# A change to a kernel

A Trainium2 kernel in raw Bass. Each change is traced through the code before it is run; then its result is given, and at the end why.

## The inputs

From the reference program:

~~~python
D_MODEL = 2048
BATCH = 1
SEQ = 512
DEPTH = 1
DEC_BATCH = 8
DEC_SEQ = 4
PAST_LEN = 1024
PAGE_SIZE = 128
N_HEADS = 8
N_KV_HEADS = 2
GQA = N_HEADS // N_KV_HEADS
HEAD_DIM = 128
ATTN_W = N_HEADS * HEAD_DIM
KV_W = N_KV_HEADS * HEAD_DIM
GATE_COLS = 3 * N_HEADS
BLOCK_CMP = 32
STRIDE_CMP = 16
CMP_HID = 256
SEL_BLOCK = 64
TOP_N = 16
WINDOW = 512
Q_BLOCK = 128
CONV_CH = D_MODEL - ATTN_W
CONV_W = 31
IN_COLS = ATTN_W + 6 * KV_W + GATE_COLS + 2 * CONV_CH
D_FF = 5632
FFN_CONV_W = 3
N_MEM = 256
MEM_HEADS = 4
MEM_HEAD_DIM = 128
MEM_W = MEM_HEADS * MEM_HEAD_DIM
ATTN_SCALE = HEAD_DIM ** -0.5
MEM_SCALE = MEM_HEAD_DIM ** -0.5
EPS = 1e-6
kernel_name = 'hymba_nsa_conformer_step'
~~~

The reference program's inputs, by name, type and shape:

~~~text
x_prompt: float32 [1, 512, 2048]
x_sample: float32 [8, 4, 2048]
cache_k_cmp: float32 [1, 80, 128, 2, 128]
cache_v_cmp: float32 [1, 80, 128, 2, 128]
cache_k_sel: float32 [1, 80, 128, 2, 128]
cache_v_sel: float32 [1, 80, 128, 2, 128]
cache_k_win: float32 [1, 8, 512, 2, 128]
cache_v_win: float32 [1, 8, 512, 2, 128]
state_conv: float32 [1, 8, 30, 1024]
state_ffn_conv: float32 [1, 8, 2, 5632]
cache_mem_k: float32 [1, 8, 256, 4, 128]
cache_mem_v: float32 [1, 8, 256, 4, 128]
page_table: int32 [8, 8]
mem_prompt: float32 [1, 256, 2048]
norm_mix_g: float32 [1, 2048]
w_in: float32 [1, 2048, 4632]
b_gate: float32 [1, 24]
cmp_k_pe: float32 [1, 32, 128]
cmp_k_w1: float32 [1, 4096, 256]
cmp_k_b1: float32 [1, 256]
cmp_k_w2: float32 [1, 256, 128]
cmp_v_pe: float32 [1, 32, 128]
cmp_v_w1: float32 [1, 4096, 256]
cmp_v_b1: float32 [1, 256]
cmp_v_w2: float32 [1, 256, 128]
conv_w: float32 [1, 31, 1024]
conv_b: float32 [1, 1024]
conv_ln_g: float32 [1, 1024]
conv_ln_b: float32 [1, 1024]
grp_norm_attn_g: float32 [1, 1024]
grp_norm_conv_g: float32 [1, 1024]
w_out: float32 [1, 2048, 2048]
norm_mem_g: float32 [1, 2048]
mem_norm_g: float32 [1, 2048]
w_mq: float32 [1, 2048, 512]
w_mk: float32 [1, 2048, 512]
w_mv: float32 [1, 2048, 512]
w_mo: float32 [1, 512, 2048]
norm_ffn_g: float32 [1, 2048]
w_ffn_gate: float32 [1, 2048, 5632]
w_ffn_up: float32 [1, 2048, 5632]
ffn_conv_w: float32 [1, 3, 5632]
ffn_conv_b: float32 [1, 5632]
w_ffn_down: float32 [1, 5632, 2048]
norm_final_g: float32 [2048]
~~~

## The kernel

This version passes the check below. Parts that the changes do not touch are left out, as marked.

~~~python
from contextlib import ExitStack
import numpy as np
import concourse.bass as bass
from concourse import mybir
F32 = mybir.dt.float32
I32 = mybir.dt.int32
ALU = mybir.AluOpType
ACT = mybir.ActivationFunctionType
AX_X = mybir.AxisListType.X
ds = bass.ds
P = 128
D = 2048
KT = D // P
SEQ = 512
NB, NT = 8, 4
SAMP = NB * NT
TOK = SEQ + SAMP
HALF = TOK // 2
QB = SEQ // P
HEADS, KV, GQA, DH = 8, 2, 4, 128
ATT = HEADS * DH
KVW = KV * DH
GATES = 3 * HEADS
CCH = D - ATT
CT = CCH // P
# ... lines 26 to 34 left out
BLK, STR, HID = 32, 16, 256
# ... lines 36 to 47 left out
T_Q, T_KC, T_VC, T_KS, T_VS, T_KW, T_VW = 0, 8, 10, 12, 14, 16, 18
N_QKV = 20
# ... lines 50 to 52 left out
PRODUCTS = 7
# ... lines 54 to 80 left out
    def __init__(self, eng, sem, base=0):
        self.eng, self.sem, self.n = eng, sem, base
# ... lines 83 to 90 left out
def hybrid_step(nc, A, O):
    _, CONST_AT, _ = constants()
    NCONST = max(b for _, b in CONST_AT.values())
    with ExitStack() as ctx:
        def sb(name, shape, dt=F32):
            return ctx.enter_context(nc.sbuf_tensor(name, shape, dt))
        def sem(name):
            return ctx.enter_context(nc.semaphore(name))
        XR = sb("xT_region_b", [P, 2 * KT * TOK + 32])
        XT = XR[:, 0:KT * TOK].rearrange("p (a b) -> p a b", a=KT)
        RB = XR[:, KT * TOK + 32:]
        SPILL = nc.dram_tensor("residual_spill", (P, KT * TOK), F32, kind="Internal").ap()
        RC = sb("region_c", [P, N_QKV * TOK])
        RF = sb("region_f", [P, KT * TOK])
        RING = sb("weight_ring", [P, 4, 2048])
        VT = sb("v_tok", [P, 5, 4, DH])
        CST = sb("consts", [P, NCONST])
        ONES = sb("ones", [P, P])
        CONVP = sb("convp", [P, CT, 35])
# ... lines 110 to 122 left out
        PS = ctx.enter_context(nc.psum_tensor("ps", [P, 8, 512], F32))
# ... lines 124 to 132 left out
        def flat(t, off, *shape, rows=P):
            n = int(np.prod(shape))
            v = t[0:rows, off:off + n]
            names = "abcd"[:len(shape)]
            if len(shape) == 1:
                return v
            return v.rearrange(f"p ({' '.join(names)}) -> p {' '.join(names)}", **dict(zip(names, shape)))
# ... lines 140 to 143 left out
        HTL = flat(RB, 0, KT, TOK)
        C = flat(RC, 0, N_QKV, TOK)
        MIX = flat(RF, 0, KT, TOK)
# ... lines 147 to 163 left out
        KX = [[(flat(XR, 0, STR - 1, 2, WIDE), 0, STR - 1), (flat(RF, 1536, 1, 2, WIDE), STR - 1, STR)],
              [(flat(XR, STR * 2 * WIDE, STR, 2, PAIRS), 0, STR)]]
        def kx_at(half, l):
            rows, l0, _ = KX[half][l >= STR - 1 and half == 0]
            return rows[:, l - l0]
        EXA = EX[:, :, :].rearrange("p a b -> p (a b)")
        SUMR = [EXA[:, HID * s:HID * (s + 1)] for s in range(3)]
# ... lines 171 to 178 left out
        VC = flat(RF, 0, 2 * SEG, DH)
        VCP = flat(RF, 2048, KV, DH)
        PGS = [flat(RF, 2304 + 1024 * s, 4, KVW) for s in range(2)]
# ... lines 182 to 187 left out
        s_gain = [sem("gained_by_act"), sem("gained_by_dve")]
        s_xsq = sem("first_squares_ready")
# ... lines 190 to 194 left out
        s_slab = [sem(f"slab_loaded{j}") for j in range(4)]
        s_used = [sem(f"slab_used{j}") for j in range(4)]
        s_ps = [sem(f"psum_pair_read{j}") for j in range(4)]
        s_tr = sem("transposed")
# ... lines 199 to 211 left out
        s_sg = sem("glu_sigmoid")
        s_u = sem("glu_gated")
        s_cv = sem("conv_tile_done")
        s_cvl = sem("conv_own")
        s_mu = sem("ln_centered")
# ... lines 217 to 222 stand in the diff
        jobs, total = {}, 0
        for name, n in (("x", 20), ("vec", 1), ("conv", 1), ("state", 4), ("cmpp", 1),
                        ("gate", 1), ("ucap", 4), ("gsmp", 1), ("kvtok", 10), ("pages", 12), ("kvlast", 5), ("cmp", 60), ("attn", 48),
                        ("s_cmp", 4), ("s_win", 2 * NB), ("s_sel", 4 * NB), ("s_p", 8), ("s_o", 4),
                        ("memr", 8), ("memk", 2), ("mp", 8), ("ms", 2 * NB), ("msp", 1),
# ... lines 228 to 230 left out
        def end_of(name):
            names = list(jobs)
            k = names.index(name)
            return jobs[names[k + 1]] if k + 1 < len(names) else total
        def turned(eng, upto):
            for p in range(2):
# ... lines 237 to 243 stand in the diff
            ffn_plan.append((f0, n, g, g + n))
            g += n + 8
            f0 += n
        FFN_PAIRS = g
        OUT_TICKS = 4 * OUT_PAIRS
        FFN_TICKS = OUT_TICKS + sum(7 * n + 32 for n in FFN_CHUNKS)
        NRM, c = {}, 0
        for k, (name, n) in enumerate((("mix", 0), ("lnmu", 8), ("lnvar", 8), ("gconv", 8), ("gattn", 8),
                                       ("mem", 0), ("ffn", 0))):
            NRM[name] = (k, c, n)
            c += n
        ROOTS = {n: k - (k > 1) for n, (k, _, _) in NRM.items()}
        HBASE, c = {}, 0
        for name, n in (("mix", 16), ("gconv", 8), ("gattn", 8), ("mem", 16), ("ffn", 16)):
# ... lines 258 to 266 left out
        for p_ in range(4):
            for l in range(STR):
                if l % 2 == 0 and p_ < 3:
                    PAGE_AT[8 * p_ + 8 + l // 2] = c
                    c += 2
                if l == 3 and p_:
                    W2_AT[p_ - 1] = c
# ... lines 274 to 279 stand in the diff
        def kv_stored(kk):
            return 16 * sum(kv_stores(j) for j in range(kk) if j % 3 == kk % 3)
        SQ = [EX[:, k, 0:TOK] for k in range(2)]
        def bank(k):
            return PS[:, 6 + k % 2, :]
        def x_bank(k):
            return PS[:, (k - jobs["x"]) % 8, :]
        def x_job(k):
            tt, m = divmod(k - jobs["x"], 4)
# ... lines 289 to 293 left out
        def conv_job(k):
            return [(CONVP[:, :, :].rearrange("p a b -> p (a b)"), bank(k)[:, 0:CT * 35])]
# ... lines 296 to 302 left out
        def kvtok_job(k):
            kk = k - jobs["kvtok"] if k < end_of("kvtok") else 10 + k - jobs["kvlast"]
            m, tt = divmod(kk, 5)
            n = P if tt < 4 else SAMP
            src = bank(k).rearrange("p (a d) -> p a d", a=4)
            out = [(KVR[kk % 3][0:n], src[0:n])]
            if m:
                out.append((VT[0:n, tt, 2 * m - 2:2 * m, :], src[0:n, 2:4]))
            return out
        def gsmp_job(k):
            return [(GSMP[:, :, :].rearrange("p k j -> p (k j)"), bank(k)[:, 0:6])]
# ... lines 314 to 320 stand in the diff
            return [(UR[which][0:n, m * 512:m * 512 + 512], bank(k)[0:n, :])]
        def page_job(step, kv):
            b, pg4 = divmod(step % 8, 2)
            at = (b * KV + kv) * (CHUNKS // 2) + pg4 * 16
            src = bank(PAGE_AT[step] + kv).rearrange("p (m e l) -> p l e m", e=2, l=STR)
            return [(rows[:, :, :, at:at + 16], src[:, l0:l1]) for rows, l0, l1 in KX[step // 8 % 2]]
        def w2_job(p_, n):
            kind, half = divmod(p_, 2)
# ... lines 329 to 336 left out
        PBUF = [flat(RB, 4352 * s, GQA, 1055) for s in range(2)] + [flat(XR, 0, GQA, 1055)]
# ... lines 338 to 344 left out
        def attn_pieces(u):
            kv, qb = UNITS[u]
            out = [(j * P, P, VT[:, j, 2 + kv, :]) for j in range(qb + 1)]
            out += [(512 + j * P, P, VT[:, j, kv, :]) for j in range(qb + 1)]
# ... lines 349 to 368 left out
        s_sp = sem("residual_spilled")
# ... lines 370 to 452 left out
        EXF = EX[:, :, :].rearrange("p a b -> p (a b)")
        X1, U2, U3, U4 = EXF[:, 40:312], EXF[:, 312:584], EXF[:, 860:1132], EXF[:, 1132:1404]
# ... lines 455 to 572 left out
        def _(sp):
# ... lines 574 to 582 left out
            def glu_slabs(i, first=0, end=4):
                for j in range(first, end):
                    if type(i) is not int:
                        sp.wait_ge(s_used[j], i + SGR["glu"])
                    col = i * 256 + (GLU + (j // 2) * P + (j % 2) * CCH)
                    sp.dma_start(RING[:, j, :].rearrange("p (t n) -> p t n", t=KT),
                                 w_tiles(w_in)[:, :, ds(col, P)]).then_inc(s_slab[j], 16)
# ... lines 590 to 606 left out
            sp.dma_start(SPILL, XR[:, 0:KT * TOK]).then_inc(s_sp, 16)
            with sp.Fori(1, 4) as i:
                glu_slabs(i)
            with sp.Fori(0, 5) as i:
                for j in range(4):
                    sp.wait_ge(s_used[j], i + SGR["qkv"])
                    sp.dma_start(RING[:, j, :].rearrange("p (t n) -> p t n", t=KT),
                                 w_tiles(w_in)[:, :, ds(i * 512 + j * P, P)]).then_inc(s_slab[j], 16)
            sp.wait_ge(s_ptb, 16)
            turned(sp, end_of("gsmp"))
            sp.wait_ge(s_cv, CT)
            sp.wait_ge(s_gm, 1)
            def w1_slab(kind, j):
                sp.wait_ge(s_used[j], SGR["w1k"] + kind)
                w1 = A[f"cmp_{'kv'[kind]}_w1"][0].rearrange("(l p) f -> p l f", p=P)
                sp.dma_start(RING[:, j, :].rearrange("p (l f) -> p l f", l=8), w1[:, 8 * j:8 * j + 8, :]).then_inc(s_slab[j], 16)
# ... lines 623 to 672 left out
            with sp.Fori(0, 3) as i:
                for k in range(2):
                    for j in range(2):
                        sp.wait_ge(s_prod, i * (2 * PRODUCTS) + (PRODUCTS * k + (4, 7)[j]))
                        load_out(k, j, ds(i * 512 + (512 + k * 256), 256))
            sp.wait_ge(s_prod, PRODUCTS * OUT_PAIRS)
            for k, n in enumerate(("w_mk", "w_mv")):
                for j in range(4):
                    sp.wait_ge(s_used[j], SGR["mk"] + k)
                    sp.dma_start(RING[:, j, :].rearrange("p (t n) -> p t n", t=4),
                                 w_tiles(A[n][0])[:, 4 * j:4 * j + 4, :]).then_inc(s_slab[j], 16)
            for j in range(4):
                sp.wait_ge(s_used[j], SGR["mq"])
                sp.dma_start(RING[:, j, :].rearrange("p (t n) -> p t n", t=KT),
                             w_tiles(A["w_mq"][0])[:, :, j * P:(j + 1) * P]).then_inc(s_slab[j], 16)
            for j in range(4):
                sp.wait_ge(s_used[j], SGR["mo"])
                sp.dma_start(RING[:, j, :].rearrange("p (t n) -> p t n", t=4),
                             w_tiles(A["w_mo"][0])[:, :, j * 512:(j + 1) * 512]).then_inc(s_slab[j], 16)
            for j in range(4):
                sp.wait_ge(s_used[j], SGR["mo"])
# ... lines 694 to 707 left out
            for f0, n, gu, gd in ffn_plan:
                def load_gate_up(i, f0=f0, gu=gu):
                    for k in range(2):
                        for j in range(2):
                            if type(i) is int:
                                if k == 0 and j == 0:
                                    for r in range(4):
                                        sp.wait_ge(s_used[r], SGR["ffn"])
                            else:
                                sp.wait_ge(s_prod, i * (2 * PRODUCTS) + (PRODUCTS * (gu + k - 2) + (4, 7)[j]))
# ... lines 718 to 721 left out
                with sp.Fori(0, 4) as i:
                    for k in range(2):
                        for j in range(2):
                            sp.wait_ge(s_prod, i * (2 * PRODUCTS) + (PRODUCTS * (gd + k - 2) + (4, 7)[j]))
# ... lines 726 to 734 left out
        def _(pe):
# ... lines 736 to 746 left out
            def groups(n, sg, pg, kts, width, rhs):
                def group(i):
                    for j in range(4):
                        pe.wait_ge(s_slab[j], i * 16 + 16 * (sg + 1))
                        if type(i) is not int:
                            pe.wait_ge(s_ps[j], i + pg)
                        w = RING[:, j, 0:kts * P].rearrange("p (t n) -> p t n", t=kts)
                        tile(j, kts, lambda kt: w[:, kt, :], rhs).then_inc(s_used[j], 1)
                steps(pe, n, group, peel=pg == 0)
            def norm_sum(name, src=None, at=0):
                _, base, n = NRM[name]
# ... lines 758 to 772 left out
            def strassen(i, q, k, lo, hi, sums, ready, ws, clear=None):
                m = lo.shape[1]
                again = type(i) is not int or q >= 2
                def quad(n):
                    pe.wait_ge(s_quad, i * (2 * PRODUCTS) + (PRODUCTS * (q - 1) + n))
# ... lines 778 to 854 left out
            def gate_products():
                pe.wait_ge(s_wg, 48)
                pe.wait_ge(s_ps[1], 1)
# ... lines 858 to 862 left out
            def first_group():
                for j in range(4):
                    pe.wait_ge(s_slab[j], 16)
# ... lines 866 to 870 left out
                    for kt in range(KT):
                        if j == 0:
                            pe.wait_ge(s_gain[kt % 2], kt // 2 + 1)
                        if j == 2:
                            pe.wait_ge(s_h, kt + 1)
                        for h in range(2):
                            mm = pe.matmul(PS[:, 2 * j + h, 0:HALF], w[:, kt, :], HTL[:, kt, h * HALF:(h + 1) * HALF],
# ... lines 878 to 880 left out
                    mm.then_inc(s_used[j], 1)
                    if j == 0:
# ... lines 883 to 885 left out
                        for h in range(2):
                            mm = pe.matmul(PS[:, 4 + h, 0:HALF], ONES[:, :], SG[:, h * HALF:(h + 1) * HALF], start=True, stop=True)
                        mm.then_inc(s_xss, 1)
                gate_products()
            def glu_group(i):
                for j in range(4):
                    pe.wait_ge(s_slab[j], i * 16 + 16)
                    pe.wait_ge(s_ps[j], i)
                    if j == 1:
                        pe.wait_ge(s_gs, 1)
                    w = RING[:, j, 0:KT * P].rearrange("p (t n) -> p t n", t=KT)
                    tile(j, KT, lambda kt: w[:, kt, :], hrhs(HTL)).then_inc(s_used[j], 1)
# ... lines 898 to 908 left out
            def beside_qkv(g):
                if g == 0:
                    k = jobs["gate"]
                    tr_bank(k)
                    for tt in range(5):
                        n = P if tt < 4 else SAMP
# ... lines 915 to 921 stand in the diff
                            tr_bank(k)
                            for a in range(4):
                                src = UC[:, 4 * m + a, 0:PREV] if which == 0 else UC[:, 4 * m + a, PREV:PREV + SAMP]
                                n = PREV if which == 0 else SAMP
                                ins = turn(bank(k)[0:n, a * P:(a + 1) * P], src)
                            ins.then_inc(s_tr, 1)
                    turned(pe, end_of("gate"))
                    k = jobs["gsmp"]
                    tr_bank(k)
                    for r in range(GQA):
                        gsrc = GTOK[0:SAMP, 4, :].rearrange("p (k g j) -> p k g j", k=KV, g=GQA)[:, :, r, :]
# ... lines 933 to 939 stand in the diff
                if g >= 3:
                    for tt in range(5):
                        n = P if tt < 4 else SAMP
                        m = g - 3
                        k = kv_at(5 * m + tt)
                        tr_bank(k)
                        for a in range(4):
                            ins = turn(bank(k)[0:n, a * P:(a + 1) * P], C[:, T_KC + 4 * m + a, tt * P:tt * P + n])
                        ins.then_inc(s_tr, 1)
                if g == 3:
                    turned(pe, jobs["kvtok"] + 5)
                    norm_sum("gconv", at=6)
            def bank_clear(g):
                if g == 0:
                    turned(pe, end_of("gate"))
                if g == 1:
                    pe.wait_ge(s_mu, 1)
                if g == 2 or g == 3:
# ... lines 958 to 973 stand in the diff
                        page_turn(2 * j + 1)
            pe.wait_ge(s_ps[3], PGR["out"])
            beside_qkv(5)
            def second_layer(p_):
                kind, half = divmod(p_, 2)
# ... lines 979 to 999 left out
            for j in range(3):
                pe.wait_ge(s_ps[j], PGR["out"])
# ... lines 1002 to 1004 left out
            w1 = RING[:, :, :].rearrange("p a (l f) -> p (a l) f", l=8)
            for p_ in range(4):
                kind, half = divmod(p_, 2)
                later = NEXT if half else NEXTW
                for l in range(STR):
                    g = p_ * STR + l
                    for j in (l // 8, 2 + l // 8):
                        pe.wait_ge(s_slab[j], 16 * (SGR["w1k"] + kind + 1))
                    pe.wait_ge(s_fir, g + 1)
                    first, last = l == 0, l == STR - 1
                    for f in range(HT):
                        c = slice(f * P, (f + 1) * P)
                        for r in ((0, 1, 2), (2, 1, 0))[f]:
                            if p_ and first:
                                pe.wait_ge(*((s_my, 2 * p_ - 1 + f), (s_yy, 4 * p_ - 3 + 2 * f), (s_yy, 4 * p_ - 2 + 2 * f))[r])
                            lhs = (SUMR[g % 3][:, c], w1[:, l, c], w1[:, STR + l, c])[r]
                            rhs = (kx_at(half, l)[:, 1, :], kx_at(half, l)[:, 0, :], DIFR[g % 3][:, 0:later])[r]
                            mm = pe.matmul(PS[:, 3 * f + r, 0:rhs.shape[1]], lhs, rhs, start=first, stop=last)
                            if f and r and half and l % 8 == 7:
                                mm.then_inc(s_used[l // 8 + 2 * (r - 1)], 1)
# ... lines 1025 to 1030 left out
            def scores(u):
# ... lines 1032 to 1040 left out
                for h in range(GQA):
# ... lines 1042 to 1046 left out
                    pe.matmul(PS[:, 2 * (s % 2) + 1, 0:n], q, C[:, T_KS + kv, 0:n], start=True, stop=True).then_inc(s_sc, 1)
# ... lines 1048 to 1076 left out
            for kv in range(KV):
# ... lines 1078 to 1081 left out
                pe.matmul(PS[:, kv, 96:128], QA[:, kv, :], C[:, T_KW + kv, SEQ:TOK], start=True, stop=True).then_inc(s_s1, 1)
# ... lines 1083 to 1172 left out
            pe.wait_ge(s_quad, PRODUCTS * OUT_PAIRS)
# ... lines 1174 to 1182 left out
            for kind in range(2):
                for j in range(4):
                    pe.wait_ge(s_slab[j], 16 * (SGR["mk"] + kind + 1))
# ... lines 1186 to 1191 left out
                    mm.then_inc(s_used[j], 1)
# ... lines 1193 to 1204 left out
            pe.wait_ge(s_h, HBASE["ffn"])
            turned(pe, end_of("memk"))
            pe.wait_ge(s_mke, 2)
            groups(1, SGR["mq"], PGR["mq"], KT, P, hrhs(HTL))
            for j in range(4):
                pe.wait_ge(s_ps[j], PGR["mo"])
# ... lines 1211 to 1275 left out
            for m in range(4):
                pe.wait_ge(s_slab[m], 16 * (SGR["mo"] + 1))
                w = RING[:, m, :].rearrange("p (t n) -> p t n", t=4)
                for j in range(4):
                    pe.wait_ge(s_ps[j], PGR["mo"] + m)
                    tile(j, MH, lambda kt: w[:, kt, j * P:(j + 1) * P], hrhs(QM)).then_inc(s_used[m] if j == 3 else s_mop, 1)
            pe.wait_ge(s_ps[0], PGR["ffn"])
# ... lines 1283 to 1289 left out
            pe.wait_ge(s_ps[3], PGR["ffn"])
# ... lines 1291 to 1297 left out
            for j in range(1, 3):
                pe.wait_ge(s_ps[j], PGR["ffn"])
            h_ready = [(s_h, HBASE["ffn"] + 8), (s_h, HBASE["ffn"] + 16), (s_tsum, 2), (s_tsum, 3), (s_tsum, 1), (s_tsum, 4)]
            for f0, n, gu, gd in ffn_plan:
# ... lines 1302 to 1313 left out
                for i in range(4):
# ... lines 1315 to 1317 left out
                    pe.wait_ge(s_quad, PRODUCTS * (gd + 2 * i + 1))
# ... lines 1319 to 1321 left out
                    first, end, _ = late_turned(i)
# ... lines 1323 to 1333 left out
            pe.wait_ge(s_quad, PRODUCTS * FFN_PAIRS)
# ... lines 1335 to 1345 left out
        def _(act):
# ... lines 1347 to 1352 left out
            def turned_tiles(name, job):
                for k in range(jobs[name], end_of(name)):
                    turned_tile(k, job)
            def first_product(i, q, k):
                act.wait_ge(s_prod, i * (2 * PRODUCTS) + (PRODUCTS * q + 1))
                if type(i) is not int or q:
                    act.wait_ge(s_quad, i * (2 * PRODUCTS) + (PRODUCTS * (q - 1) + 2))
                act.activation(X1, prod(k, 0), ACT.Copy).then_inc(s_part, 1)
            def squares(name, src, ready, pair=0):
                _, base, n = NRM[name]
                for kt in range(n):
                    ready(kt)
                    if base + kt >= 2:
                        act.wait_ge(s_ss, base + kt - 1)
                    act.activation(SQ[(base + kt) % 2], src(kt), ACT.Square).then_inc(s_sq, 1)
                act.wait_ge(s_ss, base + n)
                if ROOTS[name]:
                    act.wait_ge(s_rs, ROOTS[name])
                act.activation(halves(SG[:, :]), PAIR[pair], ACT.Sqrt, bias=cst("eps"), scale=1.0 / (n * P)).then_inc(s_rt, 1)
# ... lines 1372 to 1379 left out
            def late_root(which, pair):
                act.wait_ge(s_nss, which + 1)
                act.activation(halves(SG[:, :]), PAIR[pair], ACT.Sqrt, bias=cst("eps"), scale=1.0 / D).then_inc(s_rt, 1)
            turned_tiles("x", x_job)
            turned_tiles("vec", vec_job)
            act.wait_ge(s_tr, end_of("vec"))
            turned(act, end_of("vec"))
            for kt in range(0, KT, 2):
                act.activation(HTL[:, kt, :], XT[:, kt, :], ACT.Copy, scale=VEC[:, kt, 0:1]).then_inc(s_gain[0], 1)
            for kt in range(KT):
                if kt >= 3:
                    act.wait_ge(s_xad, kt - 2)
                act.activation(SQ[kt % 2] if kt else SG[:, :], XT[:, kt, :], ACT.Square).then_inc(s_xsq, 1)
            turned_tiles("conv", conv_job)
            turned_tiles("state", state_job)
            turned_tiles("cmpp", cmpp_job)
            act.wait_ge(s_const, 16)
            act.wait_ge(s_xss, 1)
            act.activation(halves(SG[:, :]), PAIR[2], ACT.Sqrt, bias=cst("eps"), scale=1.0 / D).then_inc(s_rt, 1)
            act.wait_ge(s_g0, 1)
            act.activation(SG[:, :], SG[:, :], ACT.Sigmoid).then_inc(s_sg, 1)
            act.wait_ge(s_used[3], 1)
            act.wait_ge(s_u, 1)
# ... lines 1403 to 1405 left out
            act.activation(halves(GT), PS[0:GATES, 2:4, 0:HALF], ACT.Sigmoid, bias=BG[:, :]).then_inc(s_gs, 1)
            def glu_gate(i):
                for t in range(2):
                    act.wait_ge(s_used[2 * t + 1], i + 1)
                    act.wait_ge(s_u, i * 2 + t)
# ... lines 1411 to 1413 left out
            def turned_rows(m):
                for kk in range(5 * m, 5 * m + 5):
                    k = kv_at(kk)
                    if k % 2 == 0 and kk >= 3:
                        act.wait_ge(s_kst[kk % 3], kv_stored(kk))
                    turned_tile(k, kvtok_job)
            def pages_turned(step):
# ... lines 1421 to 1453 stand in the diff
                    for r in range(3):
                        act.wait_ge(s_kst[r], kv_stored(15 + r))
                for n in range(W2N[p_]):
                    turned_tile(W2_AT[p_] + n, lambda k: w2_job(p_, n))
            act.wait_ge(s_h, HBASE["gattn"])
            for step in (6, 7):
                pages_turned(step)
            for p_ in range(4):
                kind, half = divmod(p_, 2)
# ... lines 1463 to 1469 left out
                for f in range(HT):
                    act.activation(HOD[f][:, 0:width], PS[:, 3 * f, 0:width], ACT.Copy).then_inc(s_my, 1)
                if p_:
                    act.wait_ge(s_tr, W2_AT[p_ - 1] + W2N[p_ - 1])
                for f in range(HT):
# ... lines 1475 to 1477 left out
                    for dst, segs, n, at in ((HIDS, SEG, CHUNKS // 2, 0), (HIDP, KV, SEQ // STR // 2, 1)):
                        if dst is HIDP and half:
                            continue
                        out = dst[:, f, :].rearrange("p (s n) -> p s n", s=segs)
                        src = HEV[f][:, at * PAIRS:at * PAIRS + segs * n].rearrange("p (s n) -> p s n", s=segs)
                        act.activation(out[:, :, 0:2 * n - 1:2], src, ACT.Gelu_apprx_tanh, bias=BIAS[:, f:f + 1])
                        src = HOD[f][:, at * PAIRS:at * PAIRS + segs * n].rearrange("p (s n) -> p s n", s=segs)
                        ins = act.activation(out[:, :, 1:2 * n - 1:2], src[:, :, 0:n - 1], ACT.Gelu_apprx_tanh, bias=BIAS[:, f:f + 1])
                ins.then_inc(s_ge, 1)
            outputs(3)
            for u in range(10):
                if u >= 2:
# ... lines 1490 to 1496 left out
                    act.activation(C[:, kv * GQA:(kv + 1) * GQA, qb * P:(qb + 1) * P],
                                   PS[:, 5, :].rearrange("p (g q) -> p g q", g=GQA), ACT.Copy).then_inc(s_ov, 1)
# ... lines 1499 to 1559 left out
            act.activation(MRT, MSQ, ACT.Sqrt, bias=cst("eps"), scale=1.0 / D).then_inc(s_mrt, 1)
# ... lines 1561 to 1572 left out
            for kind, dst in ((0, KMT), (1, VMT)):
                act.wait_ge(s_used[3], SGR["mk"] + kind + 1)
                act.activation(dst, PS[:, 2 * kind:2 * kind + 2, :], ACT.Copy).then_inc(s_mke, 1)
# ... lines 1576 to 1578 left out
            for j in range(4):
                act.wait_ge(s_used[j], SGR["mq"] + 1)
                act.activation(halves(QM[:, j, :]), PAIR[j], ACT.Copy).then_inc(s_ps[j], 1)
            for u in range(QB + 1):
# ... lines 1583 to 1590 left out
                if u:
# ... lines 1592 to 1596 left out
                    act.activation(QM[:, :, (u - 1) * P:u * P], PS[:, 4 + (u - 1) % 2, :].rearrange("p (h q) -> p h q", h=MH),
                                   ACT.Copy).then_inc(s_mov, 1)
# ... lines 1599 to 1604 left out
            act.activation(PMS, PS[:, 0, 0:NMEM], ACT.Exp, bias=MNM[:, 0, 0:1], scale=SCALE, accum_out=MSU[:, 0, 0:1]).then_inc(s_mex, 1)
            turned_tiles("msp", mem_job)
            act.wait_ge(s_mpv, QB + NB)
            act.activation(QM[:, :, SEQ:TOK], PS[:, 2, 0:P].rearrange("p (h r) -> p h r", h=MH), ACT.Copy).then_inc(s_mov, 1)
            late_squares(1, lambda kt: act.wait_ge(s_ps[kt % 4], PGR["mo"] + kt // 4 + 1))
            late_root(1, 0)
            turned_tiles("ffp", ffp_job)
            for f0, n, gu, gd in ffn_plan:
                def gate_up(i, f0=f0, gu=gu):
                    first_product(i, gu, 0)
                    first_product(i, gu + 1, 1)
                    act.wait_ge(s_quad, i * (2 * PRODUCTS) + PRODUCTS * (gu + 1))
# ... lines 1617 to 1621 left out
                    for t in range(2):
                        act.wait_ge(s_fc, i * 2 + (f0 + t + 1))
                        act.activation(FC[t], FC[t], ACT.Silu).then_inc(s_fs, 1)
# ... lines 1625 to 1637 left out
                for i in range(4):
                    first_product(0, gd + 2 * i, 0)
                    for t in range(4 * i - 4, 4 * i) if i else ():
                        final_square(t)
                        act.wait_ge(s_fsq, t + 1)
                        act.activation(XT[:, t, :], XT[:, t, :], ACT.Copy, scale=VEC[:, t, 4:5]).then_inc(s_fg, 1)
# ... lines 1644 to 1650 left out
            act.activation(FRT[0:SAMP, 4:5], PS[0:SAMP, 5, 4:5], ACT.Sqrt, bias=cst("eps", SAMP), scale=1.0 / D).then_inc(s_frt, 1)
            act.activation(FRT[:, 0:4], PS[:, 5, 0:4], ACT.Sqrt, bias=cst("eps"), scale=1.0 / D).then_inc(s_frt, 1)
            act.wait_ge(s_frs, 2)
            turned(act, end_of("y"))
            for tt in range(5):
                n = P if tt < 4 else SAMP
                act.activation(YR[tt][0:n, 0:1024], YR[tt][0:n, 0:1024], ACT.Copy, scale=FRS[0:n, tt:tt + 1]).then_inc(s_ya, 1)
        @block.vector
        def _(dve):
# ... lines 1660 to 1666 left out
            def turned_tiles(name, job):
                for k in range(jobs[name], end_of(name)):
                    turned_tile(k, job)
# ... lines 1670 to 1678 left out
            def weight_sums(i, q, k, m, ws):
                w = ffn_w(k, m)
                a11, a12, a21, a22 = w[:, 0, :, 0, :], w[:, 1, :, 0, :], w[:, 0, :, 1, :], w[:, 1, :, 1, :]
# ... lines 1682 to 1685 left out
                if begun:
                    dve.wait_ge(s_prod, i * (2 * PRODUCTS) + (PRODUCTS * (q - 1) + 5))
                dve.tensor_tensor(s1, a21, a22, ALU.add).then_inc(s_wsum, 1)
                dve.wait_ge(s_wsum, i * 8 + (4 * q + 1))
                dve.tensor_tensor(s2, s1, a11, ALU.subtract).then_inc(s_wsum, 1)
                dve.tensor_tensor(a21, a11, a21, ALU.subtract).then_inc(s_wsum, 1)
                dve.wait_ge(s_wsum, i * 8 + (4 * q + 2))
                if begun:
                    dve.wait_ge(s_prod, i * (2 * PRODUCTS) + (PRODUCTS * (q - 1) + 6))
                dve.tensor_tensor(s4, a12, s2, ALU.subtract).then_inc(s_wsum, 1)
            def done(i, q, r):
                dve.wait_ge(s_prod, i * (2 * PRODUCTS) + (PRODUCTS * q + r + 1))
            def sums(i, q, r):
                dve.wait_ge(s_quad, i * (2 * PRODUCTS) + (PRODUCTS * q + r))
            def middle(i, q, k):
                done(i, q, 2)
                dve.tensor_tensor(U2, prod(k, 2), X1, ALU.add).then_inc(s_quad, 1)
                done(i, q, 3)
                sums(i, q, 2)
                dve.tensor_tensor(U3, prod(k, 3), U2, ALU.add).then_inc(s_quad, 1)
                done(i, q, 4)
                dve.tensor_tensor(U4, prod(k, 4), U2, ALU.add).then_inc(s_quad, 1)
# ... lines 1708 to 1734 left out
            for kt in range(1, KT, 2):
                dve.tensor_scalar(HTL[:, kt, :], XT[:, kt, :], VEC[:, kt, 0:1], None, ALU.mult).then_inc(s_gain[1], 1)
            for kt in range(1, KT):
                dve.wait_ge(s_xsq, kt + 1)
# ... lines 1739 to 1749 left out
            dve.wait_ge(s_gain[0], KT // 2)
            dve.wait_ge(s_gain[1], KT // 2)
            for kt in range(KT):
                if kt < KT - 1:
                    dve.wait_ge(s_raw, kt + 1)
                else:
                    dve.wait_ge(s_used[1], 1)
                dve.tensor_tensor(HTL[:, kt, :], HTL[:, kt, :], RS[:, :], ALU.mult).then_inc(s_h, 1)
            dve.wait_ge(s_h, KT)
            STEPS = 2 * (2 + 3 + 2 + (CW - 1) + 1 + 1)
            def conv_tiles(i):
                loop = Chain(dve, s_cvl, i * STEPS)
                for t in range(2):
                    ct = i * 2 + t
                    taps, E, S = CWT[:, t, :], ext_p[t], ext_s[t]
                    loop.tick(dve.tensor_copy(CWT[:, ds(t, 1), :], CONVP[:, ds(ct, 1), :]))
                    loop.tick(dve.tensor_copy(S[:, :, 0:PREV], STT[:, ds(ct, 1), :].rearrange("p o (b t) -> p (o b) t", b=NB)))
                    dve.wait_ge(s_used[2 * t], i + 1)
                    first, second = PAIR[2 * t][:, 0, :], PAIR[2 * t][:, 1, :]
                    if type(i) is int and t == 0:
                        dve.wait_ge(s_used[1], 1)
# ... lines 1771 to 1773 left out
                    loop.tick(dve.tensor_tensor(E[:, PREV:PREV + HALF], first, SG[:, 0:HALF], ALU.mult))
                    loop.tick(dve.tensor_tensor(E[:, PREV + HALF:PREV + SEQ], second[:, 0:SEQ - HALF], SG[:, HALF:SEQ], ALU.mult))
                    loop.step(dve.tensor_tensor(S[:, :, PREV:PREV + NT], second[:, SEQ - HALF:HALF].rearrange("p (b t) -> p b t", b=NB),
                                                SG[:, SEQ:TOK].rearrange("p (b t) -> p b t", b=NB), ALU.mult))
                    dve.tensor_copy(UC[:, ds(ct, 1), 0:PREV].rearrange("p o t -> p (o t)"), E[:, SEQ:SEQ + PREV]).then_inc(s_ps[2 * t], 1)
                    dve.tensor_copy(UC[:, ds(ct, 1), PREV:].rearrange("p o (b t) -> p (o b) t", b=NB), S[:, :, PREV:]).then_inc(s_ps[2 * t + 1], 1)
# ... lines 1780 to 1782 left out
                    dve.tensor_tensor(PROD, win, tb, ALU.mult).then_inc(s_u, 1)
                    loop.tick(dve.tensor_scalar(RS[:, 0:SEQ], E[:, 0:SEQ], taps[:, 0:1], taps[:, CW:CW + 1], ALU.mult, ALU.add))
                    dve.wait_ge(s_u, ct + 1)
# ... lines 1786 to 1791 left out
                    loop.tick(dve.tensor_copy(MIX[:, ds(ct + CT, 1), 0:HALF].rearrange("p o t -> p (o t)"), RS[:, 0:HALF]))
                    dve.tensor_copy(MIX[:, ds(ct + CT, 1), HALF:].rearrange("p o t -> p (o t)"), RS[:, HALF:TOK]).then_inc(s_cv, 1)
            conv_tiles(0)
            with dve.Fori(1, 4) as i:
                conv_tiles(i)
            def turned_rows(m):
                for kk in range(5 * m, 5 * m + 5):
                    k = kv_at(kk)
                    if k % 2 == 1 and kk >= 3:
# ... lines 1801 to 1821 stand in the diff
            def prompt_rows(kind):
                for kv in range(KV):
                    at = PAIRS + kv * 16
                    src = C[:, T_KC + 2 * kind + kv, 0:SEQ].rearrange("p (m e l) -> p l e m", e=2, l=STR)
                    for rows, l0, l1 in KX[0]:
                        own.tick(dve.tensor_copy(rows[:, :, :, at:at + 16], src[:, l0:l1]))
# ... lines 1828 to 1831 left out
            turned_rows(1)
            dve.wait_ge(s_gain[0], KT // 2)
            dve.wait_ge(s_xsq, KT)
            dve.wait_ge(s_sp, 16)
# ... lines 1836 to 1838 left out
            turned_rows(2)
# ... lines 1840 to 1845 left out
            w1 = RING[:, :, :].rearrange("p a (l f) -> p (a l) f", l=8)
            def operands(p_, l):
                kind, half = divmod(p_, 2)
# ... lines 1849 to 1852 left out
                for j in (l // 8, 2 + l // 8):
                    dve.wait_ge(s_slab[j], 16 * (SGR["w1k"] + kind + 1))
# ... lines 1855 to 1863 left out
                dve.tensor_tensor(kx[:, 0, :], kx[:, 0, :], kx[:, 1, :], ALU.subtract).then_inc(s_fir, 1)
# ... lines 1865 to 2058 left out
            b11, b12, b21, b22 = [MIX[:, 8 - 8 * j:16 - 8 * j, h * HALF:(h + 1) * HALF] for j in range(2) for h in range(2)]
            dve.wait_ge(s_h, HBASE["gattn"])
            dve.tensor_tensor(OTS[0], b12, b11, ALU.subtract).then_inc(s_osum, 1)
# ... lines 2062 to 2065 left out
            dve.tensor_tensor(OTS[1], b22, OTS[0], ALU.subtract).then_inc(s_osum, 1)
            dve.tensor_tensor(b12, b22, b12, ALU.subtract).then_inc(s_osum, 1)
            dve.wait_ge(s_osum, 2)
            dve.tensor_tensor(OTS[2], b21, OTS[1], ALU.subtract).then_inc(s_osum, 1)
# ... lines 2070 to 2131 left out
            for m in range(4):
                for j in range(4):
                    if j < 3:
                        dve.wait_ge(s_mop, 3 * m + j + 1)
                    else:
                        dve.wait_ge(s_used[m], SGR["mo"] + 1)
                    dve.tensor_tensor(halves(XT[:, 4 * m + j, :]), PAIR[j], halves(XT[:, 4 * m + j, :]), ALU.add).then_inc(s_ps[j], 1)
# ... lines 2139 to 2150 left out
            b11, b12, b21, b22 = [HTL[:, 8 * j:8 * j + 8, h * HALF:(h + 1) * HALF] for j in range(2) for h in range(2)]
            ffn_normed(0, 8)
            dve.wait_ge(s_h, HBASE["ffn"] + 8)
            dve.tensor_tensor(HTS[0], b12, b11, ALU.subtract).then_inc(s_tsum, 1)
            ffn_normed(8, 16)
            dve.wait_ge(s_h, HBASE["ffn"] + 16)
            dve.wait_ge(s_tsum, 1)
            dve.tensor_tensor(HTS[1], b22, HTS[0], ALU.subtract).then_inc(s_tsum, 1)
            dve.tensor_tensor(b12, b22, b12, ALU.subtract).then_inc(s_tsum, 1)
            dve.wait_ge(s_tsum, 2)
            dve.tensor_tensor(HTS[2], b21, HTS[1], ALU.subtract).then_inc(s_tsum, 1)
# ... lines 2162 to 2169 left out
            for f0, n, gu, gd in ffn_plan:
                def gate_up(i, f0=f0, gu=gu, ticks=ticks):
# ... lines 2172 to 2203 left out
                    lo, hi = slice(0, HALF), slice(HALF, TOK)
# ... lines 2205 to 2265 left out
        def _(pool):
# ... lines 2267 to 2319 left out
def kernel(**inputs):
# ... lines 2321 to 2323 left out
    consts, _, gate_rows = constants()
# ... lines 2325 to 2334 left out
~~~

## The check

Each version is built for the chip and then run in the instruction-level simulator with its race detector on. The run must end, and the outputs must be finite and agree with the reference within bounds. A version can fail by a data race, a semaphore race, a deadlock, NaN or inf, wrong values, a read of memory that it has not written, or a refusal by the build. The simulator fills memory that was never written with NaN and refuses most reads of bytes that still belong to an earlier tile.

## Change 1, to the kernel above

~~~diff
--- before.py
+++ after.py
@@ -217,6 +217,11 @@
         s_yl = sem("ln_scaled")
         s_y = sem("conv_silu")
         s_ust = sem("conv_state_stored")
+        s_qsum = sem("input_token_sums")
+        s_qws = sem("input_weight_sums")
+        s_qp = sem("input_products")
+        s_qx = sem("input_first_copied")
+        s_qq = sem("input_products_read")
         s_spread = sem("gates_spread")
         s_out = sem("stored")
         s_pool = sem("pool_own")
@@ -237,7 +242,7 @@
                 if (upto + 1 - p) // 2:
                     eng.wait_ge(s_te[p], (upto + 1 - p) // 2)
         SGR = {"glu": 0, "qkv": 4, "w1k": 9, "w1v": 10, "mk": 11, "mv": 12, "mq": 13, "mo": 14, "ffn": 15}
-        PGR = {"glu": 0, "qkv": 4, "out": 9, "mq": 9, "mo": 10, "ffn": 14}
+        PGR = {"glu": 0, "qkv": 4, "out": 6, "mq": 6, "mo": 7, "ffn": 11}
         OUT_PAIRS = KT // 2
         ffn_plan, g, f0 = [], OUT_PAIRS, 0
         for n in FFN_CHUNKS:
@@ -274,6 +279,12 @@
                     c += W2N[p_ - 1]
         W2_AT[3] = c
         assert c + W2N[3] == end_of("cmp")
+        QTS = [flat(XR, 2176 * s, 8, HALF) for s in range(4)]
+        QWS = [flat(RC, T_KW * TOK, 1024), flat(RC, T_KW * TOK + 1024, 1024), flat(VT[:, :, :, :].rearrange("p a b c -> p (a b c)"), 0, 1024)]
+        QX, *QU = [flat(VT[:, :, :, :].rearrange("p a b c -> p (a b c)"), 1024 + HALF * s, HALF) for s in range(4)]
+        QREAD = (0, 1, 2, 3, 5, 6, 7)
+        def q_bank(q, r):
+            return PS[:, (PRODUCTS * q + r) % 6, 0:HALF]
         def kv_stores(kk):
             m, tt = divmod(kk, 5)
             return 2 * NB if m == 2 and tt == 4 else 2
@@ -314,7 +325,7 @@
         def gate_job(k):
             return [(GTOK[:, 0:4, :], bank(k)[:, 0:96].rearrange("p (a g) -> p a g", a=4)),
                     (GTOK[0:SAMP, 4, :], bank(k)[0:SAMP, 96:120])]
-        UR = [flat(RC, T_KW * TOK, CCH), flat(RC, T_VW * TOK, CCH)]
+        UR = [flat(RF, CCH * s, CCH) for s in range(2)]
         def ucap_job(k):
             which, m = divmod(k - jobs["ucap"], 2)
             n = PREV if which == 0 else SAMP
@@ -915,7 +926,7 @@
                         ins = turn(bank(k)[0:n, tt * GATES:(tt + 1) * GATES], GT[:, tt * P:tt * P + n])
                     ins.then_inc(s_tr, 1)
                 if g == 1:
-                    pe.wait_ge(s_u, CT)
+                    pe.wait_ge(s_cv, CT)
                     for which in range(2):
                         for m in range(2):
                             k = jobs["ucap"] + 2 * which + m
@@ -933,7 +944,6 @@
                         mm = pe.matmul(bank(k)[:, 0:6].rearrange("p (k j) -> p k j", k=KV), SELG[:, r, :], gsrc, start=(r == 0), stop=(r == GQA - 1))
                     mm.then_inc(s_tr, 1)
                     turned(pe, end_of("gsmp"))
-                    pe.wait_ge(s_cv, CT)
                     norm_sum("lnmu", lambda kt: MIX[:, CT + kt, :], at=6)
                 if g == 2:
                     norm_sum("lnvar", at=6)
@@ -958,16 +968,66 @@
                     pe.wait_ge(s_rt, g)
                 if g == 4:
                     turned(pe, end_of("pages"))
+            def input_product(q, r, lhs, rhs, slabs=()):
+                n = PRODUCTS * q + r
+                if n < 6:
+                    pe.wait_ge(s_ps[n // 2], PGR["qkv"] + 1)
+                else:
+                    q0, r0 = divmod(n - 6, PRODUCTS)
+                    if r0:
+                        pe.wait_ge(s_qq, PRODUCTS * q0 + QREAD[r0])
+                    else:
+                        pe.wait_ge(s_qx, q0 + 1)
+                for t in range(8):
+                    mm = pe.matmul(q_bank(q, r), lhs[:, t * P:(t + 1) * P], rhs[:, t, :], start=(t == 0), stop=(t == 7))
+                    if t < len(slabs):
+                        mm.then_inc(s_used[slabs[t]], 1)
+                mm.then_inc(s_qp, 1)
+            lo, hi = HTL[:, 0:8, :], HTL[:, 8:16, :]
+            def input_pair(g, q, k):
+                top, bottom = RING[:, 2 * k, :], RING[:, 2 * k + 1, :]
+                pe.wait_ge(s_slab[2 * k], 16 * (SGR["qkv"] + g + 1))
+                input_product(q, 0, top[:, 0:1024], lo[:, :, 0:HALF])
+                input_product(q, 1, top[:, 1024:2048], hi[:, :, 0:HALF])
+                if k:
+                    bank_clear(g)
+                pe.wait_ge(s_qsum, 2)
+                pe.wait_ge(s_qws, 4 * q + 2)
+                input_product(q, 2, QWS[1], QTS[1])
+                pe.wait_ge(s_slab[2 * k + 1], 16 * (SGR["qkv"] + g + 1))
+                pe.wait_ge(s_qsum, 3)
+                pe.wait_ge(s_qws, 4 * q + 3)
+                input_product(q, 3, bottom[:, 0:1024], QTS[3])
+                if k == 0:
+                    if g == 1:
+                        pe.wait_ge(s_ps[3], PGR["qkv"] + 1)
+                    else:
+                        pe.wait_ge(s_qq, PRODUCTS * 2 * (g - 1))
+                    beside_qkv(g)
+                input_product(q, 4, QWS[0], QTS[0])
+                pe.wait_ge(s_qsum, 4)
+                input_product(q, 5, bottom[:, 1024:2048], QTS[2])
+                pe.wait_ge(s_qws, 4 * q + 4)
+                input_product(q, 6, QWS[2], hi[:, :, HALF:TOK], slabs=(2 * k, 2 * k + 1))
             for g in range(5):
+                if 1 <= g <= 3:
+                    for k in range(2):
+                        input_pair(g, 2 * (g - 1) + k, k)
+                    continue
                 for j in range(4):
                     pe.wait_ge(s_slab[j], 16 * (SGR["qkv"] + g + 1))
-                    pe.wait_ge(s_ps[j], PGR["qkv"] + g)
+                    if g:
+                        pe.wait_ge(s_qx, 6)
+                        pe.wait_ge(s_qq, PRODUCTS * 6)
+                    else:
+                        pe.wait_ge(s_ps[j], PGR["qkv"])
                     if j == 3:
                         bank_clear(g)
                     w = RING[:, j, 0:KT * P].rearrange("p (t n) -> p t n", t=KT)
                     tile(j, KT, lambda kt: w[:, kt, :], hrhs(HTL)).then_inc(s_used[j], 1)
                     if j == 0:
-                        pe.wait_ge(s_ps[3], PGR["qkv"] + g)
+                        if g == 0:
+                            pe.wait_ge(s_ps[3], PGR["qkv"])
                         beside_qkv(g)
                     if g == 4 and j < 3:
                         page_turn(2 * j)
@@ -1421,33 +1481,40 @@
                 for kv in range(KV):
                     turned_tile(PAGE_AT[step] + kv, lambda k: page_job(step, kv))
             for g in range(5):
+                if 1 <= g <= 3:
+                    for k in range(2):
+                        q = 2 * (g - 1) + k
+                        if q:
+                            act.wait_ge(s_qq, PRODUCTS * (q - 1) + 2)
+                        act.wait_ge(s_qp, PRODUCTS * q + 1)
+                        act.activation(QX, q_bank(q, 0), ACT.Copy).then_inc(s_qx, 1)
+                        if g == 1 and k == 0:
+                            turned_tiles("ucap", ucap_job)
+                            turned_tiles("gsmp", gsmp_job)
+                        if g == 2 and k == 0:
+                            squares("lnvar", lambda kt: MIX[:, CT + kt, :], lambda kt: act.wait_ge(s_mu, kt + 1), pair=3)
+                        if g == 2 and k == 1:
+                            for kt in range(CT):
+                                act.wait_ge(s_yl, kt + 1)
+                                act.activation(MIX[:, CT + kt, :], MIX[:, CT + kt, :], ACT.Silu, bias=CONVP[:, kt, 33:34]).then_inc(s_y, 1)
+                        if g == 3 and k == 0:
+                            act.wait_ge(s_ust, 16 * (1 + NB))
+                            turned_rows(0)
+                            squares("gconv", lambda kt: MIX[:, CT + kt, :], lambda kt: act.wait_ge(s_y, kt + 1), pair=3)
+                    continue
                 for j in range(4):
                     act.wait_ge(s_used[j], SGR["qkv"] + 1 + g)
-                    if g == 4 and j == 0:
-                        act.wait_ge(s_ust, 16 * (1 + NB))
                     act.activation(halves(C[:, 4 * g + j, :]), PAIR[j], ACT.Copy).then_inc(s_ps[j], 1)
                     if j == 0:
                         if g == 0:
                             turned_tiles("gate", gate_job)
-                        if g == 1:
-                            turned_tiles("ucap", ucap_job)
-                            turned_tiles("gsmp", gsmp_job)
-                        if g == 2:
-                            squares("lnvar", lambda kt: MIX[:, CT + kt, :], lambda kt: act.wait_ge(s_mu, kt + 1), pair=3)
-                        if g >= 3:
-                            turned_rows(g - 3)
-                        if g == 3:
-                            squares("gconv", lambda kt: MIX[:, CT + kt, :], lambda kt: act.wait_ge(s_y, kt + 1), pair=3)
-                    if g == 4 and j < 3:
-                        if j == 0:
+                        else:
+                            turned_rows(1)
                             act.wait_ge(s_gain[1], KT // 2)
                             act.wait_ge(s_sp, 16)
+                    if g == 4 and j < 3:
                         pages_turned(2 * j)
                         pages_turned(2 * j + 1)
-                    if g == 2 and j == 2:
-                        for kt in range(CT):
-                            act.wait_ge(s_yl, kt + 1)
-                            act.activation(MIX[:, CT + kt, :], MIX[:, CT + kt, :], ACT.Silu, bias=CONVP[:, kt, 33:34]).then_inc(s_y, 1)
             turned_rows(2)
             def outputs(p_):
                 if p_ == 2:
@@ -1801,21 +1868,99 @@
                         dve.wait_ge(s_kst[kk % 3], kv_stored(kk))
                     turned_tile(k, kvtok_job)
             turned_tiles("gate", gate_job)
+            dve.wait_ge(s_tr, end_of("gate"))
+            b11, b12, b21, b22 = [HTL[:, 8 * j:8 * j + 8, h * HALF:(h + 1) * HALF] for j in range(2) for h in range(2)]
+            dve.wait_ge(s_gain[0], KT // 2)
+            dve.wait_ge(s_xsq, KT)
+            dve.wait_ge(s_sp, 16)
+            dve.tensor_tensor(QTS[0], b12, b11, ALU.subtract).then_inc(s_qsum, 1)
+            dve.wait_ge(s_qsum, 1)
+            dve.tensor_tensor(QTS[1], b22, QTS[0], ALU.subtract).then_inc(s_qsum, 1)
+            def input_weight_sums(q):
+                g, k = q // 2 + 1, q % 2
+                top, bottom = RING[:, 2 * k, :], RING[:, 2 * k + 1, :]
+                a11, a12, a21, a22 = top[:, 0:1024], top[:, 1024:2048], bottom[:, 0:1024], bottom[:, 1024:2048]
+                for j in range(2):
+                    dve.wait_ge(s_slab[2 * k + j], 16 * (SGR["qkv"] + g + 1))
+                if q:
+                    dve.wait_ge(s_qp, PRODUCTS * (q - 1) + 5)
+                dve.tensor_tensor(QWS[0], a21, a22, ALU.add).then_inc(s_qws, 1)
+                dve.wait_ge(s_qws, 4 * q + 1)
+                dve.tensor_tensor(QWS[1], QWS[0], a11, ALU.subtract).then_inc(s_qws, 1)
+                dve.tensor_tensor(a21, a11, a21, ALU.subtract).then_inc(s_qws, 1)
+                dve.wait_ge(s_qws, 4 * q + 2)
+                if q:
+                    dve.wait_ge(s_qp, PRODUCTS * (q - 1) + 7)
+                dve.tensor_tensor(QWS[2], a12, QWS[1], ALU.subtract).then_inc(s_qws, 1)
+            def input_tiles(q):
+                return [C[:, 4 + 2 * q + a, h * HALF:(h + 1) * HALF] for a in range(2) for h in range(2)]
+            def input_first(q):
+                dve.wait_ge(s_qp, PRODUCTS * q + 2)
+                dve.wait_ge(s_qx, q + 1)
+                dve.tensor_tensor(input_tiles(q)[0], q_bank(q, 1), QX, ALU.add).then_inc(s_qq, 1)
+            def input_middle(q):
+                U2, U3, _ = QU
+                dve.wait_ge(s_qp, PRODUCTS * q + 3)
+                dve.tensor_tensor(U2, q_bank(q, 2), QX, ALU.add).then_inc(s_qq, 1)
+                dve.wait_ge(s_qp, PRODUCTS * q + 4)
+                dve.wait_ge(s_qq, PRODUCTS * q + 2)
+                dve.tensor_tensor(U3, q_bank(q, 3), U2, ALU.add).then_inc(s_qq, 1)
+            def input_last(q):
+                c11, c12, c21, c22 = input_tiles(q)
+                U2, U3, U4 = QU
+                dve.wait_ge(s_qp, PRODUCTS * q + 5)
+                dve.tensor_tensor(U4, q_bank(q, 4), U2, ALU.add).then_inc(s_qq, 1)
+                dve.wait_ge(s_qq, PRODUCTS * q + 3)
+                dve.tensor_tensor(c22, q_bank(q, 4), U3, ALU.add).then_inc(s_qq, 1)
+                dve.wait_ge(s_qp, PRODUCTS * q + 6)
+                dve.tensor_tensor(c21, q_bank(q, 5), U3, ALU.add).then_inc(s_qq, 1)
+                dve.wait_ge(s_qp, PRODUCTS * q + 7)
+                dve.wait_ge(s_qq, PRODUCTS * q + 4)
+                dve.tensor_tensor(c12, q_bank(q, 6), U4, ALU.add).then_inc(s_qq, 1)
+            input_weight_sums(0)
+            dve.wait_ge(s_qsum, 2)
+            dve.tensor_tensor(QTS[3], b22, b12, ALU.subtract).then_inc(s_qsum, 1)
+            dve.tensor_tensor(QTS[2], b21, QTS[1], ALU.subtract).then_inc(s_qsum, 1)
+            input_first(0)
+            input_middle(0)
             turned_tiles("ucap", ucap_job)
             turned_tiles("gsmp", gsmp_job)
+            input_last(0)
+            input_weight_sums(1)
             dve.wait_ge(s_ss, NRM["lnmu"][1] + CT)
             own.step(dve.tensor_scalar(halves(RS[:, :]), PAIR[3], 1.0 / CCH, None, ALU.mult))
             for kt in range(CT):
                 dve.tensor_tensor(MIX[:, CT + kt, :], MIX[:, CT + kt, :], RS[:, :], ALU.subtract).then_inc(s_mu, 1)
+            input_first(1)
+            input_middle(1)
+            input_last(1)
+            input_weight_sums(2)
+            input_first(2)
+            input_middle(2)
+            input_last(2)
+            input_weight_sums(3)
             dve.wait_ge(s_mu, CT)
             inverse_root()
+            input_first(3)
             for kt in range(CT):
                 dve.scalar_tensor_tensor(out=MIX[:, CT + kt, :], in0=MIX[:, CT + kt, :], scalar=CONVP[:, kt, 32:33], in1=RS[:, :],
                                          op0=ALU.mult, op1=ALU.mult).then_inc(s_yl, 1)
+            input_middle(3)
+            input_last(3)
+            input_weight_sums(4)
+            input_first(4)
+            input_middle(4)
+            dve.wait_ge(s_ust, 16 * (1 + NB))
+            turned_rows(0)
+            input_last(4)
+            input_weight_sums(5)
             dve.wait_ge(s_yl, CT)
-            turned_rows(0)
             inverse_root()
+            input_first(5)
             normed(CT, lambda kt: MIX[:, CT + kt, :], lambda kt: MIX[:, CT + kt, :], lambda kt: CONVP[:, kt, 34:35])
+            input_middle(5)
+            input_last(5)
+            dve.wait_ge(s_qq, PRODUCTS * 6)
             def pages_turned(step):
                 for kv in range(KV):
                     turned_tile(PAGE_AT[step] + kv, lambda k: page_job(step, kv))
~~~

### Trace

1. The hunks, in order.
   - Semaphores `s_qsum`, `s_qws`, `s_qp`, `s_qx`, `s_qq` are added.
   - `PGR` becomes out 6, mq 6, mo 7, ffn 11.
   - `QTS` is placed in XR, `QWS` in RC and VT, `QX`/`QU` in VT; `QREAD` and `q_bank` (banks 0-5) are added.
   - `UR` moves from RC to RF.
   - `ucap` transposes wait `s_cv` instead of `s_u`.
   - PE groups 1-3 become six seven-product Strassen pairs.
   - ACT copies product 0 and keeps its norm and turn work.
   - DVE gains operand sums and combinations around its norm work.

2. Spaces.
   - QTS: 4 x 2176 = 8704 columns = KT*TOK, ending 32 columns before HTL.
   - QWS[0:2]: RC 8704..10752, below 10880.
   - QWS[2] is VT 0..1024 and QX/QU are VT 1024..2112, below 2560.
   - UR is RF 0..2048, below PGS at 2304 and the convolution's MIX tiles from 8*544 = 4352.
   - Everything is an alias, so SBUF does not grow.

3. Algebra. A slab holds 16 input tiles for 128 outputs, so `top[:, 0:1024]` is a11 over inputs 0-7 and `top[:, 1024:2048]` is a12.
   - Weight sums: S1 = a21+a22, S2 = S1-a11, S3 = a11-a21 in place, S4 = a12-S2.
   - Token sums: QTS0 = b12-b11, QTS1 = b22-QTS0, QTS3 = b22-b12, QTS2 = b21-QTS1.
   - Products: a11·b11, a12·b21, S2·QTS1, S3·QTS3, S1·QTS0, a22·QTS2, S4·b22.
   - Outputs: c11 = P0+P1; U2 = P0+P2; U3 = U2+P3; c22 = U3+P4; c21 = U3+P5; c12 = U2+P4+P6. With QTS2's sign reversed, the plus in c21 is right.
   - Tiles 4+2q+a equal 4g+2k+a: q=0 gives 4,5, q=3 gives 10,11, q=5 gives 14,15.

4. Can PE overwrite an unread bank?
   - n=0..5 wait `s_ps[n//2] >= 5`, ACT's group-0 reads.
   - n=6 reuses bank 0 and waits `s_qx >= 1`; n=7 waits `s_qq >= 1`.
   - n=10 reuses bank 4, read twice, and waits 5, the increment of c22.
   - n=23 reuses n=17 (q=2, r=3) and waits 14+3 = 17. n=41 reuses n=35 (q=5, r=0) and waits `s_qx >= 6`.
   - Group 4 waits `s_qx` 6 and `s_qq` 42. Closed.

5. Are the weight buffers reused safely? `QWS[0]` for q waits `s_qp >= 7(q-1)+5`, past products 2 and 4. `QWS[2]` waits 7(q-1)+7, past product 6. The in-place a21 write follows `s_qws >= 4q+1`, so its earlier reader has finished. PE product 3 waits 4q+3. Product 6 waits 4q+4 before raising `s_used`, so SP cannot reload a slab DVE still reads. Its increments on t=0 and t=1 precede its end, but it reads no slab; the Trainium skill says matmuls complete in program order. `s_used` still rises once per slab per group.

6. QX and the U buffers. ACT rewrites QX after `s_qq >= 7(q-1)+2`, covering both readers. U2's next write follows the wait for 7(q-1)+4. U3 and U4 are rewritten after waits at or above 7q+2, beyond all old readers. The Trainium skill says DVE draining does not make a same-engine read-after-write safe; each dependent read has a wait: 7q+2 before U3, 7q+3 before c22, 7q+4 before c12, `s_qsum` 1 and 2 before the token sums' readers.

7. XR overwrite by QTS. Readers of XT include the ACT gain copies and squares and the spill DMA. DVE waits `s_gain[0]` 8, `s_xsq` 16 and `s_sp` 16; its own gains were awaited before normalization. Later page writes into XR on ACT follow `s_used[0] >= 9`, raised by PE after every product. DVE's follow `s_qq >= 42`. Ordered.

8. VT and RC. `turned_rows(0)` has m=0 and writes no VT. ACT calls `turned_rows(1)` after group 4's first slab; DVE after the `s_qq` 42 wait. ACT overwrites C tiles 16-19 in group 4 after QWS's last product. Early aliases of these regions are in omitted lines; DVE's added wait for the gate transposes precedes its first write there.

9. UR in RF. PE waits all eight `s_cv` before `ucap`, so both evacuators write after convolution ends. UR's readers are the `s_ust` stores. ACT and DVE both wait 16*(1+8) = 144 before `turned_rows(0)`, hence before page or prompt rows reach RF 1536.

10. Could that earlier `s_ust` wait hang? SP's iteration i=4 waits `s_used` 8, which needs group 3 done, which needs `turned_rows(0)`. A state store queued on SP behind that loop would close a cycle. The store lines are left out and the printed SP lines show none there. The old group 3 already needed kv row stores before `s_used[1]` reached 8, so those cannot sit behind the loop on SP. Nothing printed makes a cycle.

11. DVE, ACT and PE for q=0,1. PE runs products 0-3; DVE completes `input_middle(0)` from `s_qp` 4. PE enters `beside_qkv(1)`; ACT has QX(0) done and serves `ucap` and `gsmp`, as does DVE. PE finishes lnmu and products 4-6; DVE runs last(0), sums(1), then lnmu. PE's q=1 products 0 and 1 need `s_qq` 1 and 2, then `bank_clear(1)` needs `s_mu` 1, which DVE gives before `input_first(1)`. No cycle.

12. q=2..5. PE waits `s_qq` 14 before lnvar; DVE's last(1) supplies it. ACT squares after QX(2), giving `s_rt` 2 for `bank_clear(2)`. ACT copies QX(3) before its silu waits; DVE does first(3), the scaling, then middle(3). At q=4, PE waits 28, so C tiles 8-11 are complete before transposition; DVE turns rows after middle(4), which needs only products done before those transposes. ACT then squares gconv, giving `s_rt` 3, and QX(5). DVE's inverse root, first(5) and last(5) follow. Group 4 transposes tiles 12-15 after 42.

13. Banks 6 and 7 are never product banks. Norm results there are consumed before reuse, through `s_mu`, `s_rt` and `s_qq`. Pair reads number glu 4, group 0 one, group 4 one: 6 for `out`; differences 0, 1 and 4 keep mq, mo and ffn right.

14. DVE operands are fp32, start at partition 0 and take at most one PSUM input each; ACT and PE operands are equally ordinary. PE writes 272 columns per bank, under 512.

15. Ranking: no printed fault stands. Riskiest is QTS over XR, closed by the `s_gain`, `s_xsq` and `s_sp` waits. The remaining risk is omitted aliases and the queue issuing the state stores. The forecast is a pass.

Verdict before the run: it passes the check (chance of passing: 77 in 100).

### Result

The version passed the check. It also gave the right result on a Trainium2 chip.

## Why change 1 passed

A near version failed with a data race:

~~~text
RaceCondition: Single-core race (core 0)
WRITE(region_f) without proper synchronization with prior op READ(region_f) which is DVE instruction #502, but this WRITE is only synchronized with DVE instructions through #489. The current op is SDMA packets on HWDGE queue of SP (qSPDynamicHW) engines 0,1,2,3,4,5,6,7,8,9,10,11,12,13,14,15 (#67 on engine 0).
Prior Instruction I-14208 : DVE TensorTensor wait:S[input_products]>=40 out=[dt.float32@region_f_set+2960:[[8704, 128], [1, 272]]] in=[dt.float32@ps_set+1536:[[4096, 128], [1, 272]], dt.float32@region_f_set+2416:[[8704, 128], [1, 272]]] op=AluOpType.add  update:S[input_products_read]++1
[cut]
~~~

From that version to this one:

~~~diff
--- before.py
+++ after.py
@@ -282,6 +282,5 @@
         QTS = [flat(XR, 2176 * s, 8, HALF) for s in range(4)]
         QWS = [flat(RC, T_KW * TOK, 1024), flat(RC, T_KW * TOK + 1024, 1024), flat(VT[:, :, :, :].rearrange("p a b c -> p (a b c)"), 0, 1024)]
-        QX = flat(RF, 1536, HALF)
-        QU = [flat(RF, 2416 + HALF * s, HALF) for s in range(3)]
+        QX, *QU = [flat(VT[:, :, :, :].rearrange("p a b c -> p (a b c)"), 1024 + HALF * s, HALF) for s in range(4)]
         QREAD = (0, 1, 2, 3, 5, 6, 7)
         def q_bank(q, r):
@@ -327,5 +326,5 @@
             return [(GTOK[:, 0:4, :], bank(k)[:, 0:96].rearrange("p (a g) -> p a g", a=4)),
                     (GTOK[0:SAMP, 4, :], bank(k)[0:SAMP, 96:120])]
-        UR = [flat(RF, 0, CCH), flat(VT[:, :, :, :].rearrange("p a b c -> p (a b c)"), 1536, CCH)]
+        UR = [flat(RF, CCH * s, CCH) for s in range(2)]
         def ucap_job(k):
             which, m = divmod(k - jobs["ucap"], 2)
@@ -1488,6 +1487,4 @@
                         if q:
                             act.wait_ge(s_qq, PRODUCTS * (q - 1) + 2)
-                        else:
-                            act.wait_ge(s_cv, CT)
                         act.wait_ge(s_qp, PRODUCTS * q + 1)
                         act.activation(QX, q_bank(q, 0), ACT.Copy).then_inc(s_qx, 1)
~~~

The near version broke where its Strassen temporaries shared `RF` with a DMA issued from SP. `PGS` starts at column 2304 of `RF`, and each slot is 1024 wide. The near version put `QU` at `2416 + HALF * s`, so U2 (2416 to 2688) and U4 (2960 to 3232) lay inside `PGS[0]` (2304 to 3328).

Its message names DVE #502. That instruction waits for `input_products` 40 = 7*5+5, reads bank 3 and U2 at 2416, and writes U4 at 2960: the first add of `input_last(5)`. The SP DMA writing `region_f` was ordered with DVE only through #489. The DMA is likely a page load; its lines are left out.

This version keeps `QX, *QU` in `VT`, columns 1024 to 2112 of 2560, where no page load lands. `VT` has its own later writer, `turned_rows(1)`. DVE reaches it after `dve.wait_ge(s_qq, PRODUCTS * 6)`. ACT reaches it after group 4's first `s_used`, which PE raises only after `s_qq` 42. `UR` takes `RF` 0 to 2048, below `PGS`.

The rule comes from the message and code: a scratch alias needs every later writer, DMA included, ordered after its last reader. The passing run and the chip run agree.

The trace in hindsight. Step 2 carries most weight: it puts "QX/QU" in VT 1024..2112 and `UR` below `PGS` at 2304, and step 8 orders the later `VT` writers behind `s_qq` 42. The trace never asked when page DMAs fill `PGS`, and step 15 named `QTS` over XR as riskiest, so the near fault was avoided by placement noted, not by a hazard followed. Steps 8 to 10 rested partly on left-out lines: early aliases of RC and VT, the `s_ust` stores, and the queue that issues them. The pass settles those doubts for this version, the possible cycle in step 10 included.

To carry over. When a change puts new scratch in an old region, list every writer of those columns, prefetch DMAs included, and check that each waits for the scratch's last reader, or that the columns are disjoint.
